# A change to a kernel

A Trainium2 kernel in raw Bass. Each change is traced through the code before it is run; then its result is given, and at the end why.

## The inputs

From the reference program:

~~~python
D_MODEL = 1024
BATCH = 1
SEQ = 512
DEPTH = 1
S5_WIDTH = D_MODEL // 2
S5_GROUP = 16
S5_GROUPS = S5_WIDTH // S5_GROUP
S5_STATE = 64
HGRN_WIDTH = D_MODEL // 2
HGRN_HEAD_DIM = 128
HGRN_HEADS = HGRN_WIDTH // HGRN_HEAD_DIM
HGRN_CHUNK = 64
PEER_HEADS = 8
PEER_TOPK = 16
PEER_NKEYS = 128
PEER_NEXPERTS = PEER_NKEYS * PEER_NKEYS
PEER_QDIM = 256
PEER_TOKEN_BLOCK = 128
IN_COLS = S5_WIDTH + 4 * HGRN_WIDTH + 2 * D_MODEL
DEEPNORM_ALPHA = (2.0 * DEPTH) ** 0.25
DEEPNORM_BETA = (8.0 * DEPTH) ** -0.25
LN_EPS = 1e-5
RMS_EPS = 1e-6
kernel_name = "hybrid_s5_hgrn2_peer_deepnorm"
~~~

The reference program's inputs, by name, type and shape:

~~~text
x: float32 [1, 512, 1024]
w_in: float32 [1, 1024, 4608]
s5_lam_re: float32 [1, 32, 64]
s5_lam_im: float32 [1, 32, 64]
s5_b_re: float32 [1, 32, 64, 16]
s5_b_im: float32 [1, 32, 64, 16]
s5_c_re: float32 [1, 32, 16, 64]
s5_c_im: float32 [1, 32, 16, 64]
s5_d: float32 [1, 32, 16]
s5_log_step: float32 [1, 32]
s5_w_glu: float32 [1, 512, 512]
s5_b_glu: float32 [1, 512]
hgrn_lb_logits: float32 [2, 512]
hgrn_gnorm_w: float32 [1, 512]
w_pa: float32 [1, 512, 1024]
w_pb: float32 [1, 512, 1024]
w_o: float32 [1, 1024, 1024]
ln1_g: float32 [1, 1024]
ln1_b: float32 [1, 1024]
peer_w_q: float32 [1, 1024, 2048]
peer_sub_keys: float32 [1, 8, 2, 128, 128]
peer_u: float32 [1, 16384, 1024]
peer_v: float32 [1, 16384, 1024]
ln2_g: float32 [1, 1024]
ln2_b: float32 [1, 1024]
~~~

## The kernel

This version passes the check below. Parts that the changes do not touch are left out, as marked.

~~~python
from contextlib import ExitStack
import numpy as np
import concourse.bass as bass
from concourse import mybir
ALU = mybir.AluOpType
ACT = mybir.ActivationFunctionType
F32 = mybir.dt.float32
U32 = mybir.dt.uint32
U8 = mybir.dt.uint8
AX_X = mybir.AxisListType.X
P = 128
T = 512
D = 1024
NT = T // P
KD = D // P
W2 = 512
CH = W2 // P
G, NS, GH, L = 32, 64, 16, 8
NC = T // L
SCAN = 6
LEVELS = 7
HEADS = 8
K = 16
BLOCKS = NT * HEADS
FILL_SCAN, FILL_Y, FILL_LEVEL, GLU_AT, LATE = (2, 2, 1, 1, 1, 1), 4, (2, 1, 1, 1, 1, 1, 1, 0), 2, 2
NBUF = 8
ALPHA = 2.0 ** 0.25
LN_EPS = 1e-5
RMS_EPS = 1e-6
LOW = -3.0e38
ROUND = 1.5 * 2.0 ** 23
TWO_PI_A, TWO_PI_B, TWO_PI_C = 6.28125, 1.93500518798828125e-3, 3.0199159819e-7
PI = 3.1415925
CHUNK = 256
RING = 4
U_S5, U_F, U_Q, U_V, U_G, U_GA, U_GB, U_END = 0, 4, 8, 12, 16, 20, 28, 36
COL = {"u": 0, "q": 512, "f": 1024, "v": 1536, "g": 2048, "ga": 2560, "gb": 3584}
CHUNK_COLS = [COL[n] + CHUNK * i for n, m in
              (("u", 2), ("f", 2), ("q", 2), ("v", 2), ("g", 2), ("ga", 4), ("gb", 4)) for i in range(m)]
def hybrid_layer(nc, x, xT, w_in, lam_re, lam_im, b_re, b_im, c_re, c_im, d_skip, log_step, w_glu, b_glu,
                 lb_logits, gnorm, w_pa, w_pb, w_o, ln1_g, ln1_b, w_pq, keysT, peer_u, peer_v, ln2_g, ln2_b,
                 square_consts, sign_consts, iota16, level_masks, out):
    with ExitStack() as ctx:
        def sb(name, shape, dt=F32):
            return ctx.enter_context(nc.sbuf_tensor(name, shape, dt))
        def sem(name):
            return ctx.enter_context(nc.semaphore(name))
        arena = sb("arena", [P, 200 * 256])
        def part(kb, shape):
            n = int(np.prod(shape))
            v = arena[:, int(kb * 256):int(kb * 256) + n]
            if len(shape) == 1:
                return v
            names = "abcd"[:len(shape)]
            return v.rearrange(f"p ({' '.join(names)}) -> p {' '.join(names)}", **dict(zip(names, shape)))
        ring = part(0, [RING, KD, CHUNK])
        qT, fT, vS, gT = (part(32 + 8 * i, [CH, T]) for i in range(4))
        xTs = part(128, [KD, T])
        sga = part(144, [KD, T])
        sgb = part(160, [KD, T])
        WinT = part(64, [G, P])
        Toe = part(80, [G, P])
# ... lines 63 to 71 left out
        S = part(176, [G, NC])
# ... lines 73 to 75 left out
        wglu = part(72, [CH, W2])
        yT = part(176, [CH, L, NC])
        zT = part(184, [CH, L, NC])
        yaT = part(192, [CH, T])
        masks_in = part(60, [LEVELS + 1, P])
        rpw = part(196, [2, G, L])
        rpr, rpi = rpw[:, 0], rpw[:, 1]
        kT = part(80, [CH, T])
        bT = part(88, [CH, T])
        dec = [part(96, [CH, T]), part(104, [CH, T])]
        K0T = part(112, [CH, NT, P])
        sc = part(120, [CH, T])
        oT = fT
        wpa = part(64, [CH, D])
        wpb = part(80, [CH, D])
        wo = part(96, [KD, D])
        mT = part(64, [KD, T])
        x1 = part(128, [NT, D])
        yac = part(144, [NT, D])
        g1, b1 = part(160, [D]), part(164, [D])
        wq = part(0, [KD, 2048])
        keys = part(192, [2 * HEADS, P])
        ubuf = [part(64 + 4 * ((i + 4) % NBUF), [D]) for i in range(NBUF)]
        vbuf = [part(96 + 4 * i, [D]) for i in range(NBUF)]
        diag = part(160, [K, P])
        x1c = [part(168, [D]), part(172, [D])]
        x1Tc = part(176, [KD, P])
        qs = part(180, [256])
        qTs = part(181, [2, P])
        srep = part(182, [P])
        cand = part(183, [K, K])
        crep = part(184, [K * K])
        eq = part(185, [2, K, K])
        v16 = part(187, [2, K])
        i16f = part(187.25, [2, K])
        taf = part(187.5, [2, K])
        e12 = part(187.75, [2, K])
        tv = part(188, [K])
        ex = part(188.25, [K])
        ga16 = part(188.5, [K])
        g2, b2 = x1[:, 0], x1[:, 1]
        i16 = sb("i16", [P, 2, K], U32)
        ti = sb("ti", [P, K], U32)
        ta = sb("ta", [P, 2, K], U32)
        idxU = [sb(f"idxU{i}", [P, K], U32) for i in range(2)]
        idxV = [sb(f"idxV{i}", [P, K], U32) for i in range(2)]
        gates = [sb(f"gates{i}", [P, K]) for i in range(2)]
        acts = [sb(f"acts{i}", [P, K]) for i in range(2)]
        coef = [sb(f"coef{i}", [P, K]) for i in range(2)]
        nmax = sb("nmax", [P, 1])
        esum = sb("esum", [P, 1])
        erec = sb("erec", [P, 1])
        sq = sb("sq", [P, 3, P])
        ident, JT, mean = sq[:, 0, :], sq[:, 1, :], sq[:, 2, :]
        sgn2 = sb("sgn2", [P, 2])
        sgn, nsgn = sgn2[:, 0:1], sgn2[:, 1:2]
        iot = sb("iot", [P, K])
        masks = sb("masks", [P, LEVELS + 1, P], U8)
        eps = sb("eps", [P, 2])
        dsk = sb("dsk", [P, CH])
        bgl = sb("bgl", [P, CH])
        gnw = sb("gnw", [P, CH])
        lbl = sb("lbl", [P, 2, CH])
        lbs = sb("lbs", [P, 4, CH])
        lb, olb = lbs[:, 0, :], lbs[:, 1, :]
        cp = sb("cp", [P, 2, SCAN, G])
        state = part(96, [CH, P])
        stats = sb("stats", [P, 2, 6])
        mv = sb("mv", [P, 2])
        rstd = sb("rstd", [P, 2])
        PS = ctx.enter_context(nc.psum_tensor("PS", [P, 8, 512], F32))
        def sm(i):
            return small[:, G * i:G * (i + 1)]
        zU = nc.dram_tensor("zU", [CH, P, L, NC], F32, kind="Internal").ap()
        zY = nc.dram_tensor("zY", [CH, P, L, NC], F32, kind="Internal").ap()
        def by_step(z, tau):
            return z.rearrange("q (j h) t c -> h t (q j) c", h=GH)[:, tau]
        pw = small[:, G * 10:G * 10 + 2 * G * (L + 1)].rearrange("p (a g k) -> p a g k", a=2, g=G)
        prw, piw = pw[:, 0], pw[:, 1]
        s_cst = sem("s_cst"); s_msk = sem("s_msk"); s_par = sem("s_par"); s_xT = [sem(f"s_xT{i}") for i in range(4)]; s_zu = sem("s_zu"); s_zy = sem("s_zy"); s_pow = sem("s_pow"); s_pam = sem("s_pam")
        s_w = [sem(f"s_w{i}") for i in range(RING)]
        s_proj = sem("s_proj"); s_pev = sem("s_pev")
        s_dve = sem("s_dve")
        s_rtv = sem("s_rtv")
        s_act = sem("s_act")
        s_dt = sem("s_dt"); s_ath = sem("s_ath"); s_trig = sem("s_trig")
        s_wnat = sem("s_wnat"); s_wp = sem("s_wp"); s_wtp = sem("s_wtp"); s_wev = sem("s_wev")
        s_wout = sem("s_wout"); s_kps = sem("s_kps"); s_kev = sem("s_kev")
        s_toe0 = sem("s_toe0"); s_toe = sem("s_toe"); s_uc = sem("s_uc")
        s_sin = sem("s_sin"); s_S = sem("s_S"); s_cp = sem("s_cp")
        s_js = sem("s_js"); s_t1 = sem("s_t1"); s_su = sem("s_su")
        s_y = sem("s_y"); s_yc = sem("s_yc"); s_yT = sem("s_yT"); s_yd = sem("s_yd"); s_yg = sem("s_yg")
        s_glu = sem("s_glu"); s_wg = sem("s_wg"); s_z = sem("s_z"); s_ya = sem("s_ya")
        s_lbe = sem("s_lbe"); s_f = sem("s_f"); s_lf = sem("s_lf"); s_b = sem("s_b");
        s_df = sem("s_df"); s_de = sem("s_de"); s_qk = sem("s_qk"); s_sp = sem("s_sp"); s_sc = sem("s_sc")
        s_k0p = sem("s_k0p"); s_k0e = sem("s_k0e"); s_o = sem("s_o"); s_kv = sem("s_kv"); s_st = sem("s_st")
        s_oe = sem("s_oe"); s_ms = sem("s_ms"); s_rt = sem("s_rt"); s_yb = sem("s_yb")
        s_wab = sem("s_wab"); s_wbb = sem("s_wbb"); s_wo = sem("s_wo")
        s_pa = sem("s_pa"); s_pb = sem("s_pb"); s_m = sem("s_m"); s_mix = sem("s_mix"); s_x1r = sem("s_x1r")
        s_ln = sem("s_ln"); s_xi = [sem(f"s_xi{i}") for i in range(NT)]; s_lv = sem("s_lv"); s_ls = sem("s_ls")
        s_x1 = sem("s_x1"); s_y0 = sem("s_y0")
        s_wq = sem("s_wq"); s_key = sem("s_key")
        m_x1c = sem("m_x1c"); m_xp = sem("m_xp"); m_xe = sem("m_xe"); m_q = sem("m_q"); m_qe = sem("m_qe")
        m_qt = sem("m_qt"); m_qte = sem("m_qte"); m_s = sem("m_s"); m_tk = sem("m_tk")
        m_tv = sem("m_tv"); m_ex = sem("m_ex"); m_idx = sem("m_idx")
        m_gU = [sem(f"m_gU{i}") for i in range(NBUF)]
        m_gV = [sem(f"m_gV{i}") for i in range(NBUF)]
        m_dot = sem("m_dot"); m_ge = sem("m_ge"); m_co = sem("m_co"); m_dg = sem("m_dg")
        m_v = sem("m_v"); m_ya = sem("m_ya")
        s_ln2 = sem("s_ln2"); s_l2v = sem("s_l2v"); s_l2s = sem("s_l2s"); s_res = sem("s_res"); s_out = sem("s_out")
        N_PAR = 4 + 8 + 2 + 4
        N_CST = 4
        block = ctx.enter_context(nc.Block())
        def kp(w):
            return w.rearrange("(k p) n -> p k n", p=P)
        @block.sync
        def _(sp):
            def load_chunk(c):
                if c >= RING:
                    sp.wait_ge(s_proj, 2 * (c - RING) + 2)
                col = CHUNK_COLS[c]
                sp.dma_start(ring[:, c % RING], kp(w_in[:, col:col + CHUNK])).then_inc(s_w[c % RING], 16)
            load_chunk(0)
            for i in range(4):
                sp.dma_start(xTs[:, 2 * i:2 * i + 2], kp(xT)[:, 2 * i:2 * i + 2]).then_inc(s_xT[i], 16)
            load_chunk(1)
            sp.dma_start(sq[:, :, :], square_consts).then_inc(s_cst, 16)
            sp.dma_start(iot[:, :], iota16).then_inc(s_cst, 16)
            sp.dma_start(masks_in, level_masks).then_inc(s_cst, 16)
            for c in range(2, len(CHUNK_COLS)):
                load_chunk(c)
            sp.wait_ge(s_su, 4 * SCAN)
            sp.dma_start(wglu, kp(w_glu)).then_inc(s_wg, 16)
            sp.wait_ge(s_glu, CH)
            sp.dma_start(wpa, kp(w_pa)).then_inc(s_wab, 16)
            sp.wait_ge(s_proj, U_END)
            for k in range(4):
                sp.dma_start(wq[:, k], w_pq[k * P:(k + 1) * P, :]).then_inc(s_wq, 16)
            sp.wait_ge(s_o, CH * NT)
            sp.wait_ge(s_k0e, CH)
            sp.wait_ge(s_st, CH * (NT - 1))
            sp.dma_start(wpb, kp(w_pb)).then_inc(s_wbb, 16)
            sp.dma_start(wo, kp(w_o)).then_inc(s_wo, 16)
            sp.wait_ge(s_pb, KD)
            for k in range(4, KD):
                sp.dma_start(wq[:, k], w_pq[k * P:(k + 1) * P, :]).then_inc(s_wq, 16)
            sp.dma_start(keys, keysT).then_inc(s_key, 16)
            sp.wait_ge(s_m, KD)
            for i in range(NT):
                sp.dma_start(yac[:, i], x[i * P:(i + 1) * P, :]).then_inc(s_xi[i], 16)
            sp.dma_start(g1, ln1_g.partition_broadcast(P)).then_inc(s_ln, 16)
            sp.dma_start(b1, ln1_b.partition_broadcast(P)).then_inc(s_ln, 16)
            sp.wait_ge(m_x1c, 2 * HEADS + 1)
            sp.dma_start(g2, ln2_g.partition_broadcast(P)).then_inc(s_ln2, 16)
            sp.dma_start(b2, ln2_b.partition_broadcast(P)).then_inc(s_ln2, 16)
            for i in range(NT):
                sp.wait_ge(s_res, i + 1)
                sp.dma_start(out[i * P:(i + 1) * P, :], yac[:, i]).then_inc(s_out, 16)
            sp.wait_ge(s_out, 16 * NT)
        @block.gpsimd
        def _(pool):
            pool.memset(eps[:, 0:1], LN_EPS).then_inc(s_cst, 8)
            pool.memset(eps[:, 1:2], RMS_EPS).then_inc(s_cst, 8)
            pool.memset(Toe, 0.0).then_inc(s_toe0, 1)
            pool.wait_ge(s_cst, 16 * N_CST)
            pool.tensor_copy(masks[:, :, :], masks_in).then_inc(s_msk, 1)
            for q in range(CH):
                pool.wait_ge(s_pev, U_S5 + q + 1)
                pool.dma_start(zU[q], uT[:, q]).then_inc(s_zu, 16)
            pool.wait_ge(s_zu, 16 * CH)
            for tau in range(L):
                pool.dma_start(Uc[GH * tau:GH * tau + GH], by_step(zU, tau)).then_inc(s_uc, 16)
            pool.wait_ge(s_pow, 1)
            for q in range(4):
                gs = slice(8 * q, 8 * q + 8)
                if q >= 2:
                    pool.wait_ge(s_wtp, 2 * (q - 1))
                full = [P, 8, L, GH]
                bb = BB[:, gs, :].unsqueeze(2).to_broadcast(full)
                bbs = BBs[:, gs, :].unsqueeze(2).to_broadcast(full)
                pool.tensor_tensor(Wnat[q % 2], bb, rpr[:, gs].unsqueeze(3).to_broadcast(full), ALU.mult
                                   ).then_inc(s_wp, 1)
                pool.tensor_tensor(wsum, bbs, rpi[:, gs].unsqueeze(3).to_broadcast(full), ALU.mult
                                   ).then_inc(s_wp, 1)
                pool.wait_ge(s_wp, 2 * q + 2)
                pool.tensor_tensor(Wnat[q % 2], Wnat[q % 2], wsum, ALU.add).then_inc(s_wnat, 1)
                pool.wait_ge(s_wnat, q + 1)
            pool.wait_ge(s_toe0, 1)
            pool.wait_ge(s_kev, 8)
            for tau in range(L):
                n = GH * (L - tau)
                pool.dma_start(Toe[GH * tau:GH * tau + GH, :, GH * tau:P], Ksb[0:GH, :, 0:n]).then_inc(s_toe, 16)
            for lv in range(SCAN):
                w = 1 << lv
                for j in range(4):
                    gs = slice(8 * j, 8 * j + 8)
                    if lv == 0:
                        pool.wait_ge(s_S, j + 1)
                        pool.wait_ge(s_cp, 1)
                    else:
                        pool.wait_ge(s_su, 4 * (lv - 1) + j + 1)
                    pool.tensor_tensor(scan1[:, gs, w:], S[:, gs, 0:NC - w],
                                       cp[:, 0, lv, gs].unsqueeze(2).to_broadcast([P, 8, NC - w]),
                                       ALU.mult).then_inc(s_t1, 1)
            pool.wait_ge(s_yc, 4)
            for tau in range(L):
                pool.dma_start(by_step(zY, tau), Yc[GH * tau:GH * tau + GH]).then_inc(s_zy, 16)
            pool.wait_ge(s_zy, 16 * L)
            pool.dma_start(yT, zY.rearrange("q p t c -> p q t c")).then_inc(s_yT, 16)
            def until(s, value):
                pool.wait_ge(s, value)
                pool.nop(nofuse=True)
            def gather_u(n, par, k):
                if k == 0:
                    until(m_idx, n + 1)
                if isinstance(n, int) and n == 0 and k == 4:
                    pool.wait_ge(s_mix, 2 * NT)
                if not (isinstance(n, int) and n == 0 and k < NBUF):
                    until(m_dot, K * n + (k - NBUF + 1))
                pool.indirect_dma_start(ubuf[k % NBUF], None, peer_u,
                                        bass.IndirectOffsetOnAxis(idxU[par][:, k:k + 1], 0)
                                        ).then_inc(m_gU[k % NBUF], 16)
            def gather_v(n, par, k):
                if k == 0:
                    until(m_co, n + 1)
                if not (isinstance(n, int) and n == 0 and k < NBUF):
                    until(m_v, K * n + (k - NBUF + 1))
                pool.indirect_dma_start(vbuf[k % NBUF], None, peer_v,
                                        bass.IndirectOffsetOnAxis(idxV[par][:, k:k + 1], 0)
                                        ).then_inc(m_gV[k % NBUF], 16)
            def gathers(n, par, u=True, v=True):
                lead = 4
                for k in range(K + lead):
                    if u and k < K:
                        gather_u(n, par, k)
                    if v and k >= lead:
                        gather_v(n - 1, 1 - par, k - lead)
            pool.wait_ge(s_m, KD)
            gathers(0, 0, v=False)
            gathers(1, 1)
            with pool.Fori(2, BLOCKS, 2) as n:
                gathers(n, 0)
                gathers(n + 1, 1)
            gathers(BLOCKS, 0, u=False)
        @block.scalar
        def _(act):
            count = [0]
            def chain(ins):
                count[0] += 1
                ins.then_inc(s_act, 1)
                act.wait_ge(s_act, count[0])
            for half in range(2):
                rows = slice(NS * half, NS * half + NS)
                act.dma_start(sm(0)[rows, :], lam_re).then_inc(s_par, 16)
                act.dma_start(sm(1)[rows, :], lam_im).then_inc(s_par, 16)
                act.dma_start(X[rows], (b_re, b_im)[half]).then_inc(s_par, 16)
                act.dma_start(Xs[rows], (b_im, b_re)[half]).then_inc(s_par, 16)
                act.dma_start(CX[rows], (c_re, c_im)[half]).then_inc(s_par, 16)
                act.dma_start(CXs[rows], (c_im, c_re)[half]).then_inc(s_par, 16)
            act.dma_start(sm(2), log_step.partition_broadcast(P)).then_inc(s_par, 16)
            act.dma_start(lbl[:, :, :], lb_logits).then_inc(s_par, 16)
            act.dma_start(dsk[:, :], d_skip).then_inc(s_par, 16)
            act.dma_start(bgl[:, :], b_glu).then_inc(s_par, 16)
            act.dma_start(gnw[:, :], gnorm).then_inc(s_par, 16)
            act.dma_start(sgn2[:, :], sign_consts).then_inc(s_par, 16)
            act.wait_ge(s_par, 16 * N_PAR)
            act.activation(sm(3), sm(2), ACT.Exp).then_inc(s_dt, 1)
            act.wait_ge(s_lbe, 1)
            act.activation(lbs[:, 2:4, :], lbs[:, 2:4, :], ACT.Exp).then_inc(s_lbe, 1)
            act.wait_ge(s_ath, 1)
            act.activation(sm(6), sm(4), ACT.Exp).then_inc(s_trig, 1)
            act.wait_ge(s_ath, 2)
            act.activation(sm(7), sm(5), ACT.Sin, scale=0.5).then_inc(s_trig, 1)
            act.activation(sm(8), sm(5), ACT.Sin).then_inc(s_trig, 1)
            def unit(m):
                act.wait_ge(s_proj, m + 1)
                bank = PS[:, m % 2]
                if m < U_F:
                    act.activation(uT[:, m], bank.rearrange("p (c t) -> p t c", t=L), ACT.Copy).then_inc(s_pev, 1)
                elif m < U_Q:
                    act.activation(fT[:, m - U_F], bank, ACT.Sigmoid).then_inc(s_pev, 1)
                elif m < U_V:
                    act.activation(qT[:, m - U_Q], bank, ACT.Silu).then_inc(s_pev, 1)
                elif m < U_G:
                    c, th = (m - U_V) // 2, (m - U_V) % 2
                    act.activation(vS[:, 2 * th:2 * th + 2, CHUNK * c:CHUNK * c + CHUNK],
                                   bank.rearrange("p (a c) -> p a c", a=2), ACT.Copy).then_inc(s_pev, 1)
                elif m < U_GA:
# ... lines 364 to 382 left out
            for j in range(4):
                act.wait_ge(s_sin, j + 1)
                act.activation(S[:, 8 * j:8 * j + 8, :], PS[:, 4 + j].rearrange("p (a b) -> p a b", a=8),
                               ACT.Copy).then_inc(s_S, 1)
            fill = list(range(U_V, U_END))
            def fill_in(n):
                for _ in range(n):
                    unit(fill.pop(0))
# ... lines 391 to 428 left out
            def first_norm(i):
                act.wait_ge(s_lv, i + 1)
                act.activation(rstd[:, 0:1], mv[:, 1:2], ACT.Sqrt, bias=eps[:, 0:1]).then_inc(s_ls, 1)
                act.wait_ge(s_x1, i + 1)
                act.activation(yac[:, i], x1[:, i], ACT.Copy, scale=ALPHA).then_inc(s_y0, 1)
            def last_norm(i):
                act.wait_ge(s_l2v, i + 1)
                act.activation(rstd[:, 0:1], mv[:, 1:2], ACT.Sqrt, bias=eps[:, 0:1]).then_inc(s_l2s, 1)
            def prepare(n, par):
                if not (isinstance(n, int) and n < 2):
                    act.wait_ge(m_dot, K * (n - 1))
                    act.nop(nofuse=True)
                tile = n // HEADS
                src = x1[:, tile, :] if isinstance(n, int) else \
                    x1[:, bass.ds(tile, 1), :].rearrange("p a d -> p (a d)")
                act.activation(x1c[par], src, ACT.Copy).then_inc(m_x1c, 1)
            def prepare_rest(n):
                for h in range(2):
                    act.wait_ge(m_xp, 2 * n + h + 1)
                    act.activation(x1Tc[:, 4 * h:4 * h + 4], PS[:, h].rearrange("p (a b) -> p a b", a=4),
                                   ACT.Copy).then_inc(m_xe, 1)
                act.wait_ge(m_q, n + 1)
                act.activation(qs, PS[:, 2, 0:256], ACT.Copy).then_inc(m_qe, 1)
                act.wait_ge(m_qt, n + 1)
                act.activation(qTs, PS[:, 3, 0:256].rearrange("p (a b) -> p a b", a=2), ACT.Copy).then_inc(m_qte, 1)
            def softmax_exp(n):
                act.wait_ge(m_tv, n + 1)
                act.activation(ex, tv, ACT.Exp, bias=nmax[:, 0:1], accum_out=esum[:, 0:1]).then_inc(m_ex, 1)
            def diagonals(n, par):
                act.wait_ge(m_co, n + 1)
                if not (isinstance(n, int) and n == 0):
                    act.wait_ge(m_v, K * n)
                for k in range(K):
                    act.activation(diag[:, k], ident, ACT.Copy, scale=coef[par][:, k:k + 1]).then_inc(m_dg, 1)
            def gelu(n, par):
                act.wait_ge(m_dot, K * (n + 1))
                act.activation(ga16, acts[par][:, :], ACT.Gelu_apprx_tanh).then_inc(m_ge, 1)
            def step(n, par, first=False, last=False):
                if not last:
                    prepare(n + 1, 1 - par)
                if not first:
                    diagonals(n - 1, 1 - par)
                if not last:
                    prepare_rest(n + 1)
                    softmax_exp(n + 1)
                gelu(n, par)
# ... lines 475 to 494 left out
        def _(pe):
            def unit(m):
# ... lines 497 to 502 left out
                if U_V <= m < U_G:
                    for a in range(2):
                        t = 2 * (m % 2) + a
                        for k in range(KD):
                            last = pe.matmul(PS[:, m % 2, CHUNK * a:CHUNK * a + CHUNK],
                                             xTs[:, k, t * P:(t + 1) * P], w[:, k], start=k == 0, stop=k == KD - 1)
                else:
                    for k in range(KD):
                        if m == 0 and k % 2 == 0:
                            pe.wait_ge(s_xT[k // 2], 16)
                        last = pe.matmul(PS[:, m % 2], w[:, k, (m % 2) * P:(m % 2 + 1) * P], xTs[:, k],
                                         start=k == 0, stop=k == KD - 1)
                last.then_inc(s_proj, 1)
            for m in range(U_S5, U_V):
                unit(m)
# ... lines 518 to 537 left out
            for g in range(G):
                last = pe.matmul(PS[:, 4 + g // 8, (g % 8) * NC:(g % 8 + 1) * NC], WinT[:, g], Uc[:, g],
                                 start=True, stop=True)
                if g % 8 == 7:
                    last.then_inc(s_sin, 1)
            fill = list(range(U_V, U_END))
            def fill_in(n):
                for _ in range(n):
                    unit(fill.pop(0))
# ... lines 547 to 568 left out
            def glu():
                pe.wait_ge(s_wg, 16)
                pe.wait_ge(s_yg, 1)
                for m in range(CH):
                    if m >= 2:
                        pe.wait_ge(s_z, m - 1)
                    for k in range(CH):
                        last = pe.matmul(PS[:, 2 + m % 2], wglu[:, k, m * P:(m + 1) * P],
                                         yT[:, k].rearrange("p t c -> p (t c)"), start=k == 0, stop=k == CH - 1)
                    last.then_inc(s_glu, 1)
# ... lines 579 to 595 left out
            def project(j, w, y, done):
                for k in range(CH):
                    last = pe.matmul(PS[:, j % 2], w[:, k, j * P:(j + 1) * P], y[:, k],
                                     start=k == 0, stop=k == CH - 1)
                last.then_inc(done, 1)
            def project_a(j):
                if j == 0:
                    pe.wait_ge(s_wab, 16)
                    pe.wait_ge(s_ya, CH)
                    pe.wait_ge(s_pev, U_END - LATE)
                if j >= 2:
                    pe.wait_ge(s_pam, j - 1)
                project(j, wpa, yaT, s_pa)
# ... lines 609 to 641 left out
            project_a(7)
            pe.wait_ge(s_pam, KD)
            fill_in(LATE)
            pe.wait_ge(s_wbb, 16)
            pe.wait_ge(s_yb, CH)
            for j in range(KD):
                if j < 2:
                    pe.wait_ge(s_pev, U_END - 1 + j)
                else:
                    pe.wait_ge(s_m, j - 1)
                project(j, wpb, oT, s_pb)
            def out_project(i, e):
                if i >= 2:
                    pe.wait_ge(s_x1r, 2 * (i - 2) + e + 1)
                for k in range(KD):
                    last = pe.matmul(PS[:, 4 + 2 * (i % 2) + e], mT[:, k, i * P:(i + 1) * P],
                                     wo[:, k, 512 * e:512 * e + 512], start=k == 0, stop=k == KD - 1)
                last.then_inc(s_mix, 1)
            def rows_turned(n, par):
                pe.wait_ge(m_x1c, n + 1)
                for h in range(2):
                    if not (isinstance(n, int) and n == 0):
                        pe.wait_ge(m_xe, 2 * (n - 1) + h + 1)
                    for a in range(4):
                        c = (4 * h + a) * P
                        last = pe.transpose(PS[:, h, a * P:(a + 1) * P], x1c[par][:, c:c + P], ident)
                    last.then_inc(m_xp, 1)
            def queries(n):
                pe.wait_ge(m_xe, 2 * n + 2)
                if not (isinstance(n, int) and n == 0):
                    pe.wait_ge(m_tk, n)
                head = n % HEADS
                for k in range(KD):
                    cols = wq[:, k, bass.ds(head * 256, 256)]
                    last = pe.matmul(PS[:, 2, 0:256], x1Tc[:, k], cols, start=k == 0, stop=k == KD - 1)
                last.then_inc(m_q, 1)
            def queries_turned(n):
                pe.wait_ge(m_qe, n + 1)
                for a in range(2):
                    last = pe.transpose(PS[:, 3, a * P:(a + 1) * P], qs[:, a * P:(a + 1) * P], ident)
                last.then_inc(m_qt, 1)
            def scores(n):
                pe.wait_ge(m_qte, n + 1)
                head = n % HEADS
                for a in range(2):
                    ks = keys[:, bass.ds(head * 2 + a, 1), :].rearrange("p a n -> p (a n)")
                    last = pe.matmul(PS[:, 2, a * P:(a + 1) * P], qTs[:, a], ks, start=True, stop=True)
                last.then_inc(m_s, 1)
            def mix_values(n, par, ks):
                for k in ks:
                    if k == 0 and not (isinstance(n, int) and n < 2):
                        pe.wait_ge(m_ya, n - 1)
                    pe.wait_ge(m_dg, K * n + k + 1)
                    pe.wait_ge(m_gV[k % NBUF], 16 * (2 * n + k // NBUF + 1))
                    for e in range(2):
                        last = pe.matmul(PS[:, 4 + 2 * par + e], diag[:, k], vbuf[k % NBUF][:, 512 * e:512 * e + 512],
                                         start=k == 0, stop=k == K - 1)
                    last.then_inc(m_v, 1)
# ... lines 700 to 714 left out
            pe.wait_ge(s_oe, 2 * CH)
            pe.wait_ge(s_m, KD)
            for i in range(2):
                out_project(i, 0)
                out_project(i, 1)
            rows_turned(0, 0)
            out_project(2, 0)
            pe.wait_ge(s_wq, 16 * KD)
            queries(0)
            out_project(2, 1)
            queries_turned(0)
            out_project(3, 0)
            pe.wait_ge(s_key, 16)
            scores(0)
            out_project(3, 1)
# ... lines 730 to 739 left out
        def _(dve):
            count = [0]
            def chain(ins):
                count[0] += 1
                ins.then_inc(s_dve, 1)
                dve.wait_ge(s_dve, count[0])
            def tt(o, a, b, op):
                return dve.tensor_tensor(o, a, b, op)
            def cmul(outr, outi, ar, ai, br, bi, t):
                chain(tt(t, ar, br, ALU.mult))
                chain(tt(outr, ai, bi, ALU.mult))
                chain(tt(outr, t, outr, ALU.subtract))
                chain(tt(t, ar, bi, ALU.mult))
                chain(tt(outi, ai, br, ALU.mult))
                chain(tt(outi, t, outi, ALU.add))
# ... lines 755 to 804 left out
                def power(a, k0, kn):
                    return a[:, :, k0:k0 + kn]
                t3 = Wnat[1].rearrange("p a l h -> p (a l h)")[:, 0:G * n].rearrange("p (g k) -> p g k", g=G)
                br = prw[:, :, lo:lo + 1].to_broadcast([P, G, n])
                bi = piw[:, :, lo:lo + 1].to_broadcast([P, G, n])
                cmul(power(prw, lo + 1, n), power(piw, lo + 1, n), power(prw, 1, n), power(piw, 1, n), br, bi, t3)
            for k in range(L):
                dve.tensor_copy(rpr[:, :, L - 1 - k], prw[:, :, k])
                last = dve.tensor_scalar(rpi[:, :, L - 1 - k], piw[:, :, k], sgn, None, ALU.mult)
            chain(last)
            dve.engine_nop().then_inc(s_pow, 1)
            dve.tensor_copy(cp[:, 0, 0, :], prw[:, :, L])
            chain(dve.tensor_copy(cp[:, 1, 0, :], piw[:, :, L]))
            for lv in range(1, SCAN):
                a, b = cp[:, 0, lv - 1, :], cp[:, 1, lv - 1, :]
                cmul(cp[:, 0, lv, :], cp[:, 1, lv, :], a, b, a, b, sm(7))
            dve.engine_nop().then_inc(s_cp, 1)
            for q in range(4):
                gs = slice(8 * q, 8 * q + 8)
                full = [P, 8, L + 1, GH]
                chain(tt(Wout[:, gs], CX[:, gs, :].unsqueeze(2).to_broadcast(full),
                         prw[:, gs].unsqueeze(3).to_broadcast(full), ALU.mult))
                chain(tt(wtmp, CXs[:, gs, :].unsqueeze(2).to_broadcast(full),
                         piw[:, gs].unsqueeze(3).to_broadcast(full), ALU.mult))
                tt(Wout[:, gs], Wout[:, gs], wtmp, ALU.subtract).then_inc(s_wout, 1)
            dve.wait_ge(s_pev, U_Q)
            for h in range(CH):
                last = dve.tensor_scalar(fT[:, h], fT[:, h], olb[:, h:h + 1], lb[:, h:h + 1], ALU.mult, ALU.add)
            chain(last)
            for lv in range(SCAN):
                w = 1 << lv
                for j in range(4):
                    gs = slice(8 * j, 8 * j + 8)
                    js = PS[:, 4 + j].rearrange("p (a b) -> p a b", a=8)
                    dve.wait_ge(s_js, 4 * lv + j + 1)
                    chain(tt(scan2[:, gs, w:], js[:, :, 0:NC - w],
                             cp[:, 1, lv, gs].unsqueeze(2).to_broadcast([P, 8, NC - w]), ALU.mult))
                    dve.wait_ge(s_t1, 4 * lv + j + 1)
                    chain(tt(scan2[:, gs, w:], scan2[:, gs, w:], scan1[:, gs, w:], ALU.add))
                    tt(S[:, gs, w:], S[:, gs, w:], scan2[:, gs, w:], ALU.add).then_inc(s_su, 1)
            dve.wait_ge(s_y, 4)
            chain(dve.tensor_scalar(kT, fT, -1.0, 1.0, ALU.mult, ALU.add))
            dve.engine_nop().then_inc(s_f, 1)
            dve.memset(sc, 0.0)
            ones = dec[0][:, 0, 0:P]
            chain(dve.memset(ones, 1.0))
            dve.wait_ge(s_lf, 1)
            for h in range(CH):
                for i in range(NT):
                    ts = slice(i * P, (i + 1) * P)
                    last = dve.tensor_tensor_scan(bT[:, h, ts], ones, fT[:, h, ts], 0.0, ALU.mult, ALU.add)
            chain(last)
            dve.wait_ge(s_yT, 16)
            for m in range(CH):
                last = dve.scalar_tensor_tensor(yT[:, m].rearrange("p t c -> p (t c)"),
                                                uT[:, m].rearrange("p t c -> p (t c)"), dsk[:, m:m + 1],
                                                yT[:, m].rearrange("p t c -> p (t c)"), ALU.mult, ALU.add)
            last.then_inc(s_yd, 1)
            def level(lv):
                B = P >> (lv + 1)
                nb = CH * T // (2 * B)
                v = bT.rearrange("p h (n a b) -> p (h n) a b", a=2, b=B)
                o = dec[lv % 2].rearrange("p h (n a b) -> p (h n) a b", a=2, b=B)
                if lv >= 2:
                    dve.wait_ge(s_sp, CH * (lv - 1))
                ref = v[:, :, 0, B - 1:B].to_broadcast([P, nb, B])
                tt(o[:, :, 0, :], ref, v[:, :, 0, :], ALU.subtract)
                tt(o[:, :, 1, :], v[:, :, 1, :], ref, ALU.subtract).then_inc(s_df, 1)
            def keyed(lv):
                B = P >> (lv + 1)
                o = dec[lv % 2].rearrange("p h (n a b) -> p (h n) a b", a=2, b=B)
                q4 = qT.rearrange("p h (n a b) -> p (h n) a b", a=2, b=B)
                k4 = kT.rearrange("p h (n a b) -> p (h n) a b", a=2, b=B)
                dve.wait_ge(s_de, lv + 1)
                tt(o[:, :, 0, :], o[:, :, 0, :], k4[:, :, 0, :], ALU.mult)
                tt(o[:, :, 1, :], o[:, :, 1, :], q4[:, :, 1, :], ALU.mult).then_inc(s_qk, 1)
            def place(lv):
                for h in range(CH):
                    dve.wait_ge(s_sp, CH * lv + h + 1)
                    dve.copy_predicated(sc[:, h].rearrange("p (a b) -> p a b", a=NT),
                                        masks[:, lv, :].unsqueeze(1).to_broadcast([P, NT, P]),
                                        PS[:, 4 + h].rearrange("p (a b) -> p a b", a=NT)).then_inc(s_sc, 1)
            dve.wait_ge(s_msk, 1)
            level(0)
            level(1)
            keyed(0)
            for lv in range(LEVELS):
                if lv + 1 < LEVELS:
                    keyed(lv + 1)
                else:
                    dve.engine_nop().then_inc(s_qk, 1)
                place(lv)
                if lv + 2 < LEVELS:
                    level(lv + 2)
                if lv == GLU_AT + 1:
                    for m in range(CH):
                        dve.wait_ge(s_z, m + 1)
                        tt(yaT[:, m].rearrange("p (c t) -> p t c", t=L), yT[:, m], zT[:, m], ALU.mult
                           ).then_inc(s_ya, 1)
            place(LEVELS)
            dve.wait_ge(s_sp, CH * (LEVELS + 1))
            chain(dve.tensor_copy(dec[1], bT))
            dve.engine_nop().then_inc(s_df, 1)
            b4 = bT.rearrange("p h (i t) -> p (h i) t", t=P)
            tt(dec[0].rearrange("p h (i t) -> p (h i) t", t=P), b4[:, :, P - 1:P].to_broadcast([P, CH * NT, P]),
               b4, ALU.subtract).then_inc(s_df, 1)
            dve.wait_ge(s_df, LEVELS + 2)
            dve.wait_ge(s_de, LEVELS + 1)
            chain(dve.tensor_copy(bT[:, 0, 0:CH * NT].rearrange("p (h i) -> p h i", h=CH),
                                  dec[1].rearrange("p h (i t) -> p h i t", t=P)[:, :, :, P - 1]))
            tt(dec[1], dec[1], qT, ALU.mult).then_inc(s_qk, 1)
            dve.wait_ge(s_de, LEVELS + 2)
            tt(dec[0], dec[0], kT, ALU.mult).then_inc(s_qk, 1)
            def gate_a(j):
                dve.wait_ge(s_pa, j + 1)
                tt(sga[:, j], PS[:, j % 2], sga[:, j], ALU.mult).then_inc(s_pam, 1)
            gate_a(0)
            gate_a(1)
            dve.wait_ge(s_k0p, CH)
            for i in range(NT - 1):
                for h in range(CH):
                    kv = PS[:, 3, h * P:(h + 1) * P]
                    dve.wait_ge(s_kv, i + 1)
                    if i == 0:
                        dve.tensor_copy(state[:, h], kv).then_inc(s_st, 1)
                    else:
                        dve.wait_ge(s_o, CH * i + h + 1)
                        dve.scalar_tensor_tensor(state[:, h], state[:, h], bT[:, 0, h * NT + i:h * NT + i + 1],
                                                 kv, ALU.mult, ALU.add).then_inc(s_st, 1)
                gate_a(2 + i)
            gate_a(5)
            for h in range(CH):
                last = dve.tensor_scalar(gT[:, h], gT[:, h], gnw[:, h:h + 1], None, ALU.mult)
            chain(last)
            for h in range(CH):
                dve.wait_ge(s_oe, 2 * h + 1)
                dve.wait_ge(s_rt, h + 1)
                chain(dve.reciprocal(qT[:, h], qT[:, h]))
                chain(tt(oT[:, h], oT[:, h], qT[:, h], ALU.mult))
                tt(oT[:, h], oT[:, h], gT[:, h], ALU.mult).then_inc(s_yb, 1)
            gate_a(6)
            gate_a(7)
            for j in range(KD):
                dve.wait_ge(s_pb, j + 1)
                chain(tt(sgb[:, j], PS[:, j % 2], sgb[:, j], ALU.mult))
                tt(mT[:, j], sga[:, j], sgb[:, j], ALU.add).then_inc(s_m, 1)
            def norm(src, dst, g, b, vsem, ssem, i, done):
                for e in range(2):
                    dve.bn_stats(stats[:, e, :], src[:, 512 * e:512 * e + 512])
                chain(dve.engine_nop())
                dve.bn_aggr(mv[:, :], stats[:, :, :].rearrange("p a b -> p (a b)")).then_inc(vsem, 1)
                dve.wait_ge(ssem, i + 1)
                chain(dve.reciprocal(rstd[:, 1:2], rstd[:, 0:1]))
                chain(dve.tensor_scalar(dst, src, mv[:, 0:1], rstd[:, 1:2], ALU.subtract, ALU.mult))
                chain(tt(dst, dst, g, ALU.mult))
                tt(dst, dst, b, ALU.add).then_inc(done, 1)
            def first_norm(i):
                dve.wait_ge(s_xi[i], 16)
                for e in range(2):
                    es = slice(512 * e, 512 * e + 512)
                    dve.wait_ge(s_mix, 2 * i + e + 1)
                    dve.scalar_tensor_tensor(x1[:, i, es], yac[:, i, es], ALPHA, PS[:, 4 + 2 * (i % 2) + e],
                                             ALU.mult, ALU.add).then_inc(s_x1r, 1)
                dve.wait_ge(s_x1r, 2 * i + 2)
                norm(x1[:, i], x1[:, i], g1, b1, s_lv, s_ls, i, s_x1)
            dve.wait_ge(s_ln, 32)
            dve.wait_ge(s_cst, 16 * N_CST)
            first_norm(0)
            first_norm(1)
            STEPS = 20
            def top16(values, indices, source, scratch, flat, link):
                link(dve.max(values[:, 0:8], source))
                dve.max_index(indices[:, 0:8], values[:, 0:8], source)
                link(dve.match_replace(scratch, values[:, 0:8], source, LOW))
                link(dve.max(values[:, 8:16], scratch))
                link(dve.max_index(indices[:, 8:16], values[:, 8:16], scratch))
            def retrieve(n, par):
                at = [0]
                def link(ins):
                    at[0] += 1
                    ins.then_inc(s_rtv, 1)
                    dve.wait_ge(s_rtv, n * STEPS + at[0])
                    dve.nop(nofuse=True)
                dve.wait_ge(m_s, n + 1)
                dve.nop(nofuse=True)
                for a in range(2):
                    top16(v16[:, a], i16[:, a, :], PS[:, 2, a * P:(a + 1) * P], srep, None, link)
                dve.engine_nop().then_inc(m_tk, 1)
                link(tt(cand, v16[:, 0].unsqueeze(2).to_broadcast([P, K, K]),
                        v16[:, 1].unsqueeze(1).to_broadcast([P, K, K]), ALU.add))
                top16(tv, ti[:, :], cand.rearrange("p a b -> p (a b)"), crep, None, link)
                dve.tensor_scalar(nmax[:, :], tv[:, 0:1], -1.0, None, ALU.mult).then_inc(m_tv, 1)
                dve.tensor_copy(i16f, i16[:, :, :])
                dve.tensor_scalar(ta[:, 0, :], ti[:, :], 4, None, ALU.logical_shift_right)
                link(dve.tensor_scalar(ta[:, 1, :], ti[:, :], 15, None, ALU.bitwise_and))
                link(dve.tensor_copy(taf, ta[:, :, :]))
                full = [P, 2, K, K]
                link(tt(eq, taf.unsqueeze(3).to_broadcast(full),
                        iot[:, :].unsqueeze(1).unsqueeze(1).to_broadcast(full), ALU.is_equal))
                link(tt(eq, eq, i16f.unsqueeze(2).to_broadcast(full), ALU.mult))
                link(dve.tensor_reduce(e12, eq, AX_X, ALU.add))
                dve.scalar_tensor_tensor(idxU[par][:, :], e12[:, 0], float(P), e12[:, 1], ALU.mult, ALU.add
                                         ).then_inc(m_idx, 1)
                dve.wait_ge(m_ex, n + 1)
                link(dve.reciprocal(erec[:, :], esum[:, :]))
                link(dve.tensor_scalar(gates[par][:, :], ex, erec[:, 0:1], None, ALU.mult))
                assert at[0] == STEPS, at[0]
            def dots(n, par, ks):
                for k in ks:
                    dve.wait_ge(m_gU[k % NBUF], 16 * (2 * n + k // NBUF + 1))
                    dve.tensor_tensor_reduce(ubuf[k % NBUF], ubuf[k % NBUF], x1c[par], 1.0, 0.0, ALU.mult, ALU.add,
                                             acts[par][:, k:k + 1]).then_inc(m_dot, 1)
            def coefficients(n, par):
                if not (isinstance(n, int) and n < 2):
                    dve.wait_ge(m_v, K * (n - 1))
                dve.tensor_copy(idxV[par][:, :], idxU[par][:, :])
                dve.wait_ge(m_ge, n + 1)
                tt(coef[par][:, :], ga16, gates[par][:, :], ALU.mult).then_inc(m_co, 1)
            def add_values(n, par):
                dve.wait_ge(m_v, K * (n + 1))
                tile = n // HEADS
                row = yac[:, tile, :] if isinstance(n, int) else \
                    yac[:, bass.ds(tile, 1), :].rearrange("p a d -> p (a d)")
                tt(row, row, PS[:, 4 + 2 * par:6 + 2 * par].rearrange("p a b -> p (a b)"), ALU.add).then_inc(m_ya, 1)
            def step(n, par, first=False, last=False):
                dots(n, par, range(0, 8))
                if not last:
                    retrieve(n + 1, 1 - par)
                dots(n, par, range(8, K))
                if not first:
                    if not (isinstance(n, int) and n < 2):
                        dve.wait_ge(m_ya, n - 1)
                    pass
                coefficients(n, par)
            def adds(n, par):
                add_values(n, par)
            retrieve(0, 0)
            first_norm(2)
            first_norm(3)
            dve.wait_ge(s_y0, NT)
            step(0, 0, first=True)
            step(1, 1)
            with dve.Fori(2, BLOCKS - 2, 2) as n:
                adds(n - 2, 0)
                step(n, 0)
                adds(n - 1, 1)
                step(n + 1, 1)
            def last_norm(i):
                norm(yac[:, i], yac[:, i], g2, b2, s_l2v, s_l2s, i, s_res)
            adds(BLOCKS - 4, 0)
            dve.wait_ge(s_ln2, 32)
            last_norm(0)
            last_norm(1)
            step(BLOCKS - 2, 0)
            adds(BLOCKS - 3, 1)
            last_norm(2)
            step(BLOCKS - 1, 1, last=True)
            adds(BLOCKS - 2, 0)
            dve.wait_ge(m_ya, BLOCKS - 1)
            adds(BLOCKS - 1, 1)
            dve.wait_ge(m_ya, BLOCKS)
            last_norm(3)
_CALL = ["x", "xT", "w_in", "lam_re", "lam_im", "b_re", "b_im", "c_re", "c_im", "d_skip", "log_step", "w_glu", "b_glu",
         "lb_logits", "gnorm", "w_pa", "w_pb", "w_o", "ln1_g", "ln1_b", "w_pq", "keysT", "peer_u", "peer_v",
         "ln2_g", "ln2_b", "square_consts", "sign_consts", "iota16", "level_masks"]
def shape_constants():
    i = np.arange(P)
    ident = np.eye(P, dtype=np.float32)
    jt = np.zeros((P, P), np.float32)
    jt[NS + np.arange(NS), np.arange(NS)] = -1.0
    jt[np.arange(NS), NS + np.arange(NS)] = 1.0
    mean = np.full((P, P), 1.0 / P, np.float32)
    square = np.stack([ident, jt, mean], axis=1)
    sign = np.where(i < NS, -1.0, 1.0).astype(np.float32)
    masks = np.zeros((P, LEVELS + 1, P), np.float32)
    s, t = i[:, None], i[None, :]
    for lv in range(LEVELS):
# ... lines 1082 to 1084 left out
    return {"square_consts": square, "sign_consts": np.stack([sign, -sign], axis=1),
            "iota16": np.tile(np.arange(K, dtype=np.float32), (P, 1)), "level_masks": masks}
def kernel(**inputs):
# ... lines 1088 to 1090 left out
    def columns(v):
        return v.reshape(CH, P).T
    data = {
# ... lines 1094 to 1101 left out
        "w_pa": a["w_pa"][0], "w_pb": a["w_pb"][0], "w_o": a["w_o"][0],
        "ln1_g": a["ln1_g"][0], "ln1_b": a["ln1_b"][0], "w_pq": a["peer_w_q"][0],
        "keysT": a["peer_sub_keys"][0].reshape(2 * HEADS, P, P).transpose(2, 0, 1),
        "peer_u": a["peer_u"][0], "peer_v": a["peer_v"][0], "ln2_g": a["ln2_g"][0], "ln2_b": a["ln2_b"][0],
        **shape_constants(),
# ... lines 1107 to 1109 left out
    for name in _CALL:
        v = np.ascontiguousarray(data[name])
        arrays[f"in_{name}"] = v
        args.append(nc.dram_tensor(f"in_{name}", v.shape, mybir.dt.from_np(v.dtype), kind="ExternalInput").ap())
    args.append(nc.dram_tensor("out", (T, D), F32, kind="ExternalOutput").ap())
# ... lines 1115 to 1118 left out
~~~

## The check

Each version is built for the chip and then run in the instruction-level simulator with its race detector on. The run must end, and the outputs must be finite and agree with the reference within bounds. A version can fail by a data race, a semaphore race, a deadlock, NaN or inf, wrong values, a read of memory that it has not written, or a refusal by the build. The simulator fills memory that was never written with NaN and refuses most reads of bytes that still belong to an earlier tile.

## Change 1, to the kernel above

~~~diff
--- before.py
+++ after.py
@@ -208,23 +208,22 @@
             sp.dma_start(wglu, kp(w_glu)).then_inc(s_wg, 16)
             sp.wait_ge(s_glu, CH)
             sp.dma_start(wpa, kp(w_pa)).then_inc(s_wab, 16)
-            sp.wait_ge(s_proj, U_END)
-            for k in range(4):
-                sp.dma_start(wq[:, k], w_pq[k * P:(k + 1) * P, :]).then_inc(s_wq, 16)
             sp.wait_ge(s_o, CH * NT)
             sp.wait_ge(s_k0e, CH)
             sp.wait_ge(s_st, CH * (NT - 1))
             sp.dma_start(wpb, kp(w_pb)).then_inc(s_wbb, 16)
             sp.dma_start(wo, kp(w_o)).then_inc(s_wo, 16)
-            sp.wait_ge(s_pb, KD)
-            for k in range(4, KD):
+            sp.dma_start(keys, keysT).then_inc(s_key, 16)
+            sp.wait_ge(s_proj, U_END)
+            for k in range(4):
                 sp.dma_start(wq[:, k], w_pq[k * P:(k + 1) * P, :]).then_inc(s_wq, 16)
-            sp.dma_start(keys, keysT).then_inc(s_key, 16)
             sp.wait_ge(s_m, KD)
             for i in range(NT):
                 sp.dma_start(yac[:, i], x[i * P:(i + 1) * P, :]).then_inc(s_xi[i], 16)
             sp.dma_start(g1, ln1_g.partition_broadcast(P)).then_inc(s_ln, 16)
             sp.dma_start(b1, ln1_b.partition_broadcast(P)).then_inc(s_ln, 16)
+            for k in range(4, KD):
+                sp.dma_start(wq[:, k], w_pq[k * P:(k + 1) * P, :]).then_inc(s_wq, 16)
             sp.wait_ge(m_x1c, 2 * HEADS + 1)
             sp.dma_start(g2, ln2_g.partition_broadcast(P)).then_inc(s_ln2, 16)
             sp.dma_start(b2, ln2_b.partition_broadcast(P)).then_inc(s_ln2, 16)
~~~

### Trace

1. Hunks in order, all on the sync queue.
   - Removed after the `wpa` load: `sp.wait_ge(s_proj, U_END)` and four `wq[:, k]` loads.
   - `wpb` and `wo` now follow only the `s_o`, `s_k0e` and `s_st` waits.
   - Removed: `sp.wait_ge(s_pb, KD)`, which stood in front of `wq[:, 4:8]` and `keys`.
   - `keys` (s_key) moves directly behind the `wo` load.
   - `s_proj >= 36` and `wq[:, 0:4]` come next.
   - `wq[:, 4:8]` moves behind `s_m >= 8` and the `yac`, `g1`, `b1` loads.

2. Addresses in KiB per partition. `wq` is 0..64, 8 per k, so k 0..3 is 0..32 (the ring) and k 4..7 is 32..64 (qT, fT = oT, vS, gT). `wpb` is 80..96, over kT and bT. `wo` is 96..128, over dec, K0T, sc and state. `keys = part(192, [16, 128])` holds 2048 floats, 192..200. `yaT = part(192, [4, 512])` holds 2048 floats, the same 192..200.

3. Can the late `wq` half overwrite live data? It now follows `s_m >= 8`. The last s_m increment follows `dve.wait_ge(s_pb, j + 1)` with j = 7, so s_pb = 8 is implied. All `project(j, wpb, oT, s_pb)` reads of oT are over, and the gT and qT reads come earlier on DVE, before the `s_yb` increments that PE awaited. That half is ordered.

4. Can the early half overwrite ring slots? `s_proj >= 36` is still in front of it, and every unit increments s_proj after its last matmul. Closed by that wait.

5. Does the later issue starve a reader? PE has `pe.wait_ge(s_wq, 16 * KD)`, 128 = 8 loads, before `queries(0)`. The sync queue needs s_m = 8 for it, and PE reaches that state before `rows_turned(0, 0)`. No wait on s_wq at a partial value is printed, so sharing the semaphore is harmless. No cycle shows.

6. Do `wpb` and `wo` lose protection? Formerly `s_proj >= 36` was in front of them as well. For the last trips, `s_st >= 12` covers the final state update at i = 2, h = 3, the last DVE read of bT; kT's last read is `tt(dec[0], dec[0], kT, ...)`, earlier on the in-order DVE. `s_o >= 16` speaks for the output matmuls that read state and dec, and `s_k0e >= 4` for K0T. Their own matmul lines are left out, so this stays probable rather than proved.

7. Who last reads 192..200 as yaT? `project_a(j)` calls `project(j, wpa, yaT, s_pa)`, whose matmuls stream `y[:, k]`. The final call is the printed `project_a(7)`, followed by `pe.wait_ge(s_pam, KD)` and `fill_in(LATE)`, with LATE = 2, units 34 and 35. In the old code s_proj = 36 therefore implied that project_a(7) was done, and s_pb = 8 implied it again. Both are now behind the keys load or gone.

8. Do the remaining waits imply it? project_a(7) waits for `s_pam, 6`, i.e. gate_a(0) to gate_a(5). DVE does gate_a(2+i) after the four state updates of trip i: i = 0 gives gate 2, i = 1 gate 3, i = 2 first raises s_st to 12 and only then does gate_a(4), followed by gate_a(5). So s_st = 12 is reached before project_a(7) may start.

9. Might s_o = 16 come after project_a(7)? After project_a(7), the PE stream prints fill_in(LATE), then `pe.wait_ge(s_wbb, 16)` and `pe.wait_ge(s_yb, CH)`. The yb products need the normalised outputs, hence all output matmuls, and no s_o increment stands between project_a(7) and that wait. All 16 increments thus precede project_a(7) on PE. `s_k0e` reports K0T evacuation and says nothing of project_a(7) either.

10. Consequence: the DMA queue can pass s_o = 16, s_k0e = 4, s_st = 12 and issue wpb, wo and keys with project_a(7) outstanding. The earlier position of wpb and wo gives no order: the Trainium skill's DMA page says completion semaphores, not a shared queue, order transfers, and sync does not wait for s_wbb, s_wo or s_pa. The keys write and the yaT matmul reads have no path between them. A delay from two large loads might keep values right, but it is not synchronisation.

11. Weighing: the pair keys write against yaT read in project_a(7) is unordered on the printed lines. Wrong values through s_pa are possible only if the DMA wins in time; a race detector should report the overlap first. The forecast is a data race.

Verdict before the run: it fails with a data race (chance of passing: 5 in 100).

### Result

The version failed with a data race.

~~~text
RaceCondition: Single-core race (core 0)
WRITE(arena) without proper synchronization with prior op READ(arena) which is PE instruction #709, but this WRITE is only synchronized with PE instructions through #708. The current op is SDMA packets on HWDGE queue of SP (qSPDynamicHW) engines 0,1,2,3,4,5,6,7,8,9,10,11,12,13,14,15 (#29 on engine 0).
Prior Instruction I-2381 :  PE Matmult wait:S[s_pam]>=4 out=[dt.float32@PS_set+512:[[4096, 128], [1, 512]]] in=[dt.float32@arena_set+49152:[[51200, 128], [1, 512]], dt.float32@arena_set+17024:[[51200, 128], [1, 128]]] start_tensor_calc=True stop_tensor_calc=False tile_size=(128, 128) tile_position=(0, 0) 
Current Instruction I-100 :  SP DMACopy out=[dt.float32@arena_set+49152:[[51200, 128], [1, 2048]]] in=[dt.float32@in_keysT_set:[[2048, 128], [1, 2048]]] queue=qSPDynamicHW mode=Copy oob_is_err=True cce_op=AluOpType.bypass single_packet=False ant_dge_precooked=True  update:S[s_key]+=16
~~~

## Trying a fix

Steps 7 to 10 found this fault. Offset 49152 is 192 KiB, shared by `keys` and `yaT`. The prior matmult's `s_pam`>=4 and weight offset 17024 (`wpa` column 640) mark `project_a(5)`. The `keys` load needs `s_pa` >= KD, which covers `project_a(7)` too.

~~~diff
--- before.py
+++ after.py
@@ -214,4 +214,5 @@
             sp.dma_start(wpb, kp(w_pb)).then_inc(s_wbb, 16)
             sp.dma_start(wo, kp(w_o)).then_inc(s_wo, 16)
+            sp.wait_ge(s_pa, KD)
             sp.dma_start(keys, keysT).then_inc(s_key, 16)
             sp.wait_ge(s_proj, U_END)
~~~

The eighth `s_pa` increment sits on the last matmul of `project_a(7)`, so all printed `yaT` reads end before `keys` is written. `wpb` and `wo` are already issued, and `project_a(7)` needs only `s_pam` 6, so no cycle appears. `s_pa` stops at 8. The remaining risk is a hidden race at the late `wq` half, whose `s_m` wait implies `s_pb` 8; it looks small. Chance of passing: 93 in 100.

The patched version passed the check.

The run confirms that `sp.wait_ge(s_pa, KD)` closes the reported race and that SP does not deadlock; the patched version was not run on a chip. The patch cures the fault. It gives up only the overlap of the `keys` load with the projections that read `yaT`; `wpb` and `wo` keep their early place. Moving the `keys` load below `sp.wait_ge(s_proj, U_END)` would also order it, since PE reaches 36 only after `project_a(7)`.

## Why change 1 failed

A load may overwrite bytes that another engine reads or writes only after waits that imply the end of their last read and last write. Here the layout lines make `keys` and `yaT` one place, and the waits left in front of the load implied no end of the `yaT` reads. Before the change `s_proj` at U_END and `s_pb` at KD did.

A chip is exposed too: the Trainium skill's overview, "Trainium Architecture — The Big Picture", calls unsynchronised concurrent access to the same memory a real hazard. Whether the keys would land early enough to spoil a projection is a matter of timing, not run.

The trace in hindsight. The forecast was right. Steps 7 to 9 decided it: no remaining wait implies the end of the projections that read yaT. Steps 8 to 11 look only at `project_a(7)`, while by the message the exposed reads begin at `project_a(5)`. That the reads of `project_a(4)` are already ordered is known from the message alone, since the PE lines that hold the `s_o` increments and the earlier calls are left out. Step 3 passes over vS in 32..64, and its last reader is not printed. Step 6 rests on left-out matmul lines and leaves wpb and wo as probable; the patched version keeps those loads ahead of both `s_pa` and `s_proj` and passes, which settles that doubt for the simulator only.

To carry over. When a DMA load is moved ahead of a wait in a hand-laid arena, list every earlier name on its bytes and check that the waits still in front imply the end of the last read and last write of each, even where the removed wait names another buffer's semaphore.
